# A change to a kernel

A Trainium2 kernel in raw Bass. Each change is traced through the code before it is run; then its result is given, and at the end why.

## The inputs

From the reference program:

~~~python
D_MODEL = 1024
BATCH = 1
SEQ = 512
DEPTH = 2
D_ATTN = 512
ATTN_HEADS = 4
ATTN_QK_DIM = 64
ATTN_V_DIM = 128
Q_BLOCK = 128
REL_BUCKETS = 32
REL_MAX_DISTANCE = 128
SUBLN_EPS = 1e-5
D_HYENA = 512
HYENA_ORDER = 2
HYENA_SHORT_CONV = 3
N_DIRS = 2
FILTER_BANDS = 16
FILTER_EMB = 2 * FILTER_BANDS + 1
FILTER_WIDTH = 64
FAST_DECAY_PCT = 0.3
SLOW_DECAY_PCT = 1.5
DECAY_TARGET = 1e-2
NORM_EPS = 1e-6
FILTER_CH = N_DIRS * HYENA_ORDER * D_HYENA
W_IN_COLS = 4 * D_ATTN + 4 * D_HYENA + 2 * D_MODEL
GDN_HEADS = 4
GDN_DK = 128
GDN_DV = 128
GDN_CHUNK = 64
CONV_K = 4
MLA_HEADS = 8
MLA_Q_LORA = 384
MLA_KV_LORA = 256
MLA_NOPE = 128
MLA_ROPE = 64
MLA_DV = 128
ROPE_THETA = 10000.0
LRU_WIDTH = 512
LRU_BLOCKS = 8
LRU_BW = LRU_WIDTH // LRU_BLOCKS
RG_C = 8.0
RMS_EPS = 1e-6
L2_EPS = 1e-6
GDN_WIDTH = GDN_HEADS * GDN_DV
MLA_WIDTH = MLA_HEADS * MLA_DV
MIX_WIDTH = GDN_WIDTH + MLA_WIDTH + LRU_WIDTH
MLA_QK = MLA_NOPE + MLA_ROPE
IN_WIDTH = sum(IN_SPLITS)
def setup_inputs(seed=0):
    out = dict(first_inputs(seed))
    for name, value in second_inputs(seed + 1).items():
        if name != "x":
            out[name + "_2"] = value
    return out
def setup_inputs(seed=0):
    import zlib
    import numpy as np
    out = dict(_drawn_inputs(seed))
    spreads = {}
    factors = {'conv_b': 6.359,
     'flt_b1': 3.507,
     'flt_b2': 2.712,
     'flt_freq': 8.0,
     'norm_gain_2': 8.0,
     'gdn_out_norm_2': 8.0,
     'mla_q_norm_2': 8.0,
     'mla_kv_norm_2': 8.0,
     'lru_conv_b_2': 4.9,
     'lru_b_r_2': 27.911,
     'lru_b_i_2': 8.0,
     'final_norm_2': 26.775}
    for name, (base, spread) in spreads.items():
        noise = np.random.default_rng([zlib.crc32(name.encode()), seed]).standard_normal(out[name].shape)
        drawn = base * np.exp(spread * noise) if base else spread * noise
        out[name] = __import__('jax').numpy.asarray(drawn.astype(out[name].dtype))
    for name, factor in factors.items():
        out[name] = (out[name] * factor).astype(out[name].dtype)
    return out
~~~

## The kernel

This version passes the check below. Parts that the changes do not touch are left out, as marked.

~~~python
import math
from contextlib import ExitStack
import numpy as np
import concourse.bass as bass
from concourse import mybir
ALU = mybir.AluOpType
ACT = mybir.ActivationFunctionType
AX = mybir.AxisListType
F32 = mybir.dt.float32
F32R = mybir.dt.float32r
P = 128
S = 512
D = 1024
KT = D // P
NT = S // P
DEPTH = 2
# ... lines 17 to 45 left out
SPLIT = ("u", "q", "k", "v", "za", "zh", "gh", "ga", "lx", "gc", "gba", "lz", "mq", "mkv", "gz", "mz",
         "wo", "wo2")
PARTS = {"A0": 0, "M0": 1, "A1": 2, "M1": 3, "B0": 4, "V0": 5, "B1": 6, "V1": 7}
LATE_PARTS = {"M0": 0, "M1": 1, "V0": 2, "V1": 3}
def columns(parts):
    at, n = {}, 0
    for name, k in parts:
        at[name] = n
        n += k
    return at, n
# ... lines 56 to 61 left out
FILTERS_AFTER = {5: (0, (0, 1)), 6: (0, (2, 3)), 9: (1, (0, 1)), 10: (1, (2, 3))}
SPECTRUM_AFTER = 8
BESIDE_HYENA = {
    (0, "ut"): [("q", 0)], (0, "us"): [("q", j) for j in range(1, 4)] + [("k", j) for j in range(4)] + [("v", 0)],
    (0, "iy"): [("v", 1)], (1, "ut"): [],
    (1, "us"): [("v", 2), ("v", 3)] + [("za", j) for j in range(4)] + [("zh", 0), ("zh", 1)],
}
BESIDE_ATTENTION = [[("gh", n)] if n < KT else [("ph", n - KT)] for n in range(H * NT)]
BESIDE_LATENT = [[] for _ in range(MH * NT)]
for _h in range(1, MH):
    BESIDE_LATENT[NT * _h] = [("mz", _h - 1)]
for _h, _n in enumerate((10, 18, 22, 26)):
    BESIDE_LATENT[_n] = [("gz", _h)]
BESIDE_STATE = [[("kn", n)] if n < 4 else [("vv", n - 4)] for n in range(NC_)]
TURN_AT = {1: "vN", 2: "kN"}
BEFORE_HEAD_NORM = [(1,), (2,), (3, 4), (5,), (6, 7)]
def psum_plan():
    jobs = [("ss", "A0")] + [("bias", h, half) for h in range(H) for half in range(2)]
    def transform(kind, l, o):
        return [(kind, l, o, n) for n in range(8)]
    for l in range(DEPTH):
        jobs += [("ss", f"A{l}")] if l else []
        for j in range(12):
            jobs += [("mlp", l, j // 2)] if j in (0, 2, 4) else []
            jobs += [("u", l, j)]
            turn, tbs = FILTERS_AFTER.get(j, (0, ()))
            jobs += [("flt", l, turn, tb, d) for tb in tbs for d in range(DIRS)]
            jobs += transform("fs", l, 0) if j == SPECTRUM_AFTER else []
        for o in range(ORDERS):
            jobs += [("ut", l, o, tb) for tb in range(4)] + [(g, l, j) for g, j in BESIDE_HYENA[o, "ut"]]
            jobs += transform("fs", l, 1) if o == 0 else []
            jobs += transform("us", l, o) + [(g, l, j) for g, j in BESIDE_HYENA[o, "us"]]
            jobs += [("iy", l, o, ct) for ct in range(4)]
            jobs += [(g, l, j) for g, j in BESIDE_HYENA[o, "iy"]] if o == 0 else []
        jobs += [("vt", l, j) for j in range(4)] + [("zh", l, j) for j in range(2, 4)]
        todo = [(h, i) for h in range(H) for i in range(NT)]
        for n, (h, i) in enumerate(todo):
            if n == 0:
                jobs += [("s", l, h, i, 0), ("s", l, h, i, 1)]
            if n + 1 < len(todo):
                jobs += [("s", l, *todo[n + 1], 0), ("s", l, *todo[n + 1], 1)]
            jobs += [(g, l, j) for g, j in BESIDE_ATTENTION[n]]
            jobs += [("wt", l, h, i)] + ([("o", l, h - 1)] if i == 0 and h else [])
        jobs += [("ga", l, 0), ("o", l, H - 1)]
        for h in range(H):
            jobs += [("ga", l, j) for j in BEFORE_HEAD_NORM[h]] + [("os", l, h)]
        jobs += [("ga", l, j) for j in BEFORE_HEAD_NORM[H]]
        jobs += [(g, l, j) for g in ("pa", "wo") for j in range(KT)] + [("ps", l)]
    for l in range(DEPTH):
        jobs += [("ss", f"B{l}")] + [("lx", l, j) for j in range(4)] + [("gc", l, j) for j in range(4)]
        jobs += [("lg", l, j, gate) for j in range(4) for gate in range(2)]
        jobs += [("gc", l, j) for j in range(4, 8)] + [("gba", l)] + [("gc", l, j) for j in range(8, 12)]
        jobs += [("lz", l, j) for j in range(4)] + [("l2", l, 0), ("mq", l, 0), ("l2", l, 1), ("mq", l, 1), ("mq", l, 2)]
        jobs += [("lb", l, j) for j in range(8)] + [("gN", l)]
        jobs += [("gB", l, h, 1) for h in range(H)] + [("mkv", l, 0)]
        jobs += [("gB", l, h, 0) for h in range(H)] + [("mkv", l, 1), ("mkv", l, 2)]
        jobs += [(g, l, tt) for g in ("kk", "qk") for tt in range(NT)]
        jobs += [("qs", l), ("ks", l)] + [("X0", l, tt) for tt in range(NT)]
        for n in range(1, len(LEVELS)):
            jobs += [("P", l, n, tt) for tt in range(NT)] + ([("qr", l, n - 3)] if n >= 3 else [])
            jobs += [(TURN_AT[n], l, tt) for tt in range(NT)] if n in TURN_AT else []
            jobs += [(g, l, n, tt) for tt in range(NT) for g in (("dXT", "dX") if n < len(LEVELS) - 1 else ("dXT",))]
        jobs += [("qr", l, 3)] + [(g, l, tt) for tt in range(NT) for g in ("w", "u_")]
        for ck in range(NC_):
            jobs += [("vn", l, ck), ("qn", l, ck), ("oc", l, ck)] + ([("su", l, ck)] if ck < NC_ - 1 else [])
            jobs += [(g, l, j) for g, j in BESIDE_STATE[ck]]
        jobs += [("kn", l, h) for h in range(4, MH)] + [("on", l)]
        jobs += [("vv", l, h) for h in range(4, MH)] + [("nb", l, h) for h in range(H)]
        todo = [(h, i) for h in range(MH) for i in range(NT)]
        for n, (h, i) in enumerate(todo):
            jobs += ([("ms", l, h, i), ("ms", l, *todo[1])] if n == 0 else [])
            jobs += ([("ms", l, *todo[n + 2])] if n + 2 < len(todo) else [])
            jobs += [(g, l, j) for g, j in BESIDE_LATENT[n]]
            jobs += [("mt", l, h, i)] + ([("mo", l, h - 1)] if i == 0 and h else [])
        jobs += [("mo", l, MH - 1)]
        jobs += [("mz", l, MH - 1)] + [("wo2", l, j) for j in range(KT)]
    return jobs + [("ss", "F")]
def weight_chunks():
    split, direct = [], []
    per = {"pa": 2, "ph": 2, "qr": 2, "qn": 2, "kn": 2, "vv": 2}
# ... lines 142 to 148 stand in the diff
            direct.append((job, (g, l, n + per[g] - 1)))
    return split, direct
# ... lines 151 to 157 stand in the diff
        todo.append((-5 if n < 2 else at[direct[n - 2][1]] + 0.2, "direct", n))
    for l in range(DEPTH):
        todo += [(at["flt", l, 0, 3, 1] + 0.3, "filter weights", l), (at["u", l, 9] + 0.3, "park", l),
                 (at["iy", l, 0, 3] + 0.3, "unpark", l),
                 (at["iy", l, 1, 3] + 0.3, "bias", l), (at["os", l, H - 1] + 0.3, "x in", f"A{l}"),
                 (at["ps", l] + 0.3, "x out", f"A{l}"), (at["mo", l, MH - 1] + 0.4, "x in", f"B{l}")]
        if l:
            todo += [(at["os", l - 1, H - 1] + 0.4, "layer", l), (at["wo2", l - 1, KT - 1] + 0.3, "x out", f"B{l - 1}")]
    todo += [(at["ps", DEPTH - 1] + 0.2, "gate blocks", 0), (at["mo", 0, MH - 1] + 0.3, "gate blocks", 1)]
    return [what for _, *what in sorted(todo)]
NORMS = {"A0": 0, "A1": 1, "B0": 2, "B1": 3, "F": 4}
LV = len(LEVELS)
STEPS = {
    "post_acc": (DEPTH,), "sq_acc": (DEPTH,), "ones": (), "sel": (), "gc_rows": (DEPTH,), "beta_rows": (DEPTH,), "relb": (H,), "sq": (5, KT), "h": (5, KT), "h_hi": (8, KT), "h_lo": (4, KT // 2), "h_lo_odd": (4, KT // 2), "h_rest": (4, KT),
    "post": (DEPTH, KT), "x": (DEPTH, KT // 2), "x_odd": (DEPTH, KT // 2),
    "lam_sums": (DEPTH, 2), "lam_exp": (DEPTH,), "uc_mid": (DEPTH, 12),
    "lmax": (DEPTH, H, NT, 2), "exp": (DEPTH, H, NT, 2), "w": (DEPTH, H, NT), "o_sq": (DEPTH, H), "ya": (DEPTH, H),
    "mlp_arg": (DEPTH, 3), "mlp_sb": (DEPTH, 3), "decay": (DEPTH, ORDERS, 4), "pq1": (DEPTH, ORDERS, 4),
    "hg": (DEPTH, ORDERS), "yeo": (DEPTH, ORDERS, 4), "z_out": (DEPTH, ORDERS, 4), "zh_used": (DEPTH, 4),
    "ga_sig": (DEPTH, 2), "gh_sig": (DEPTH, 2), "gated": (DEPTH, KT), "post_sq": (DEPTH, KT),
    "lx_mid": (DEPTH, 4), "lru_y": (DEPTH,), "loga": (DEPTH, 4), "la": (DEPTH, 4), "lt": (DEPTH, 4), "lv": (DEPTH, 4),
    "lsq": (DEPTH, 4), "lh": (DEPTH, 4), "ga_dt": (DEPTH,), "ga_y": (DEPTH,), "lz_used": (DEPTH, 4),
    "l2_inv": (DEPTH, 2), "on_inv": (DEPTH,), "z_silu": (DEPTH, 3), "kr_rot": (DEPTH,), "kr": (DEPTH,), "gc_mid": (DEPTH, 12),
    "gc_sb": (DEPTH, 12), "decays": (DEPTH,), "l2_sq": (DEPTH, 8), "exp_gc": (DEPTH,),
    "exp_rest": (DEPTH,), "beta_decay": (DEPTH,), "egb": (DEPTH, H), "dexp": (DEPTH, NT), "qg": (DEPTH, H),
    "XT0": (DEPTH, NT), "Mt": (DEPTH, NT), "Mt_next": (DEPTH, LV - 2, NT), "state0": (DEPTH,), "on_sq": (DEPTH, H),
    "cq_sq": (DEPTH, 5), "cq_norm": (DEPTH, 3), "ckv_norm": (DEPTH, 2), "qr_rot": (DEPTH, 4), "qr_sb": (DEPTH, 4),
    "oc_hi": (DEPTH, 4), "oc_rest": (DEPTH, 4), "oa_hi": (DEPTH, 4), "oa_rest": (DEPTH, 4), "wo2_half": (DEPTH, KT),
    "kr_hi": (DEPTH,), "kr_lo": (DEPTH,), "qr_hi": (DEPTH, MH), "qr_lo": (DEPTH, MH), "mmax": (DEPTH, MH, NT), "mp": (DEPTH, MH, NT), "mixed": (DEPTH, 12),
}
def program(nc, t):
    ctx = ExitStack()
    with ctx:
        def sb(name, shape):
            return ctx.enter_context(nc.sbuf_tensor(name, shape, F32))
        def sem(name):
            return ctx.enter_context(nc.semaphore(name))
        h_hi = sb("h_hi", [P, KT, S])
        h_lo = sb("h_lo", [P, KT, S])
        wraw = sb("wraw", [P, 2, CHUNK])
        w_hi = sb("w_hi", [P, 2, CHUNK])
        w_lo = sb("w_lo", [P, 2, CHUNK])
        wdir = sb("wdir", [P, 2, CHUNK])
        con = sb("con", [P, NCON])
        colA = sb("colA", [P, DEPTH, NCOL_A])
        colB = sb("colB", [P, DEPTH, NCOL_B])
        ones = sb("ones", [P, P])
        onecol = sb("onecol", [P, 2 * H])
        rs = sb("rs", [P, S])
        tmp = sb("tmp", [P, 2, S])
        small = sb("small", [P, 64])
        lamv = sb("lamv", [P, 4, 64])
        mlpw = sb("mlpw", [FW, 2 * FW + DIRS * FW])
        mlpc = sb("mlpc", [DIRS * FW, 4])
        heads4 = sb("heads4", [H, DEPTH, 2])
        sel = sb("sel", [PAIR, H * P])
        relb = sb("relb", [BUCKETS, H])
        banks = [ctx.enter_context(nc.psum_tensor(f"bank{i}", [P, 512], F32)) for i in range(8)]
        ARENA = 31360
        with nc.sbuf_tensor("arena", [P, ARENA], F32) as arena:
            pass
        def region(plan):
            at, n = {}, 0
            for name, size in plan:
                at[name] = n
                n += size
            assert n <= ARENA, n
            return at
        def view(at, name, *shape):
            n = int(np.prod(shape))
            a = arena[:, at[name]:at[name] + n]
            if len(shape) == 1:
                return a
            ax = "abcd"[:len(shape)]
            return a.rearrange(f"p ({' '.join(ax)}) -> p {' '.join(ax)}", **dict(zip(ax, shape)))
        HYENA = 16640
        ra = region([("dft", 1280), ("idft", 1024), ("uc", 6144), ("q", 2048), ("k", 2048), ("v", 2048), ("za", 2048)])
        rh = region([("_", HYENA), ("pq", 4096), ("HG", 4096), ("uN", 2048), ("UV", 2048), ("ot", 1024),
                     ("fwo", 512), ("aT", 512)])
        rt = region([("_", HYENA), ("bias", H * SPAN), ("o", 2048), ("L", 2048), ("WT", 4096),
# ... lines 238 to 259 left out
        def typed(name, at, n):
            if at > typed_to[0]:
                sb(f"under_{name}", [P, at - typed_to[0]])
            typed_to[0] = at + n
            return sb(name, [P, n])
        typed_to = [0]
        def tiles8(at):
            return arena[:, at:at + KT * S].rearrange("p (k s) -> p k s", k=KT)
        rb = region([("oa", 2048), ("oc", 2048), ("mq", 1536), ("mkv", 1024), ("kr", 512), ("v", 2048), ("lt", 2048),
                     ("kbe", 2048), ("XT", 2048), ("X", 2048), ("q", 2048), ("k", 2048), ("qg", 2048), ("at", 2048),
# ... lines 270 to 276 left out
        dtm, ltm = view(rb, "at", 4, H, P), view(rb, "lt", 4, H, P)
# ... lines 278 to 295 left out
        hs.update({"A1": hs["A0"], "B0": hs["A0"], "F": hs["B1"]})
        lu, lr, li, la, lbb = (view(rb, n, 4, S) for n in ("lt", "XT", "X", "qg", "at"))
# ... lines 298 to 335 left out
        split, direct = weight_chunks()
        SPLIT_AT = {job: n for n, job in enumerate(split)}
# ... lines 338 to 341 left out
        def count(name, *index):
            n = 0
            for i, size in zip(index, STEPS[name], strict=True):
                n = n * size + NORMS.get(i, i)
# ... lines 346 to 350 left out
        def after(name, *index):
            return steps[name], count(name, *index)
# ... lines 353 to 364 left out
        def _(sp):
# ... lines 366 to 371 left out
            for kind, n in load_order():
                if kind == "split":
                    if n >= 2:
                        sp.wait_ge(lo_done, n - 1)
                    f = KT * width(split[n])
# ... lines 377 to 429 left out
                elif kind == "x out":
# ... lines 431 to 434 left out
                    else:
                        sp.wait_ge(*read("wo2", l, KT - 1))
# ... lines 437 to 443 left out
        def _(pe):
# ... lines 445 to 457 left out
            def split_tile(*job, parts=None, ps=None):
                n = SPLIT_AT[job]
                wd = width(job)
                hi, lo = (part[:, n % 2, 0:KT * wd].rearrange("p (k n) -> p k n", k=KT) for part in (w_hi, w_lo))
                begun = ps is not None
                if not begun:
                    ps = take(*job)
                pe.wait_ge(hi_done, n + 1)
                for k in range(KT):
                    if parts:
                        pe.wait_ge(*after("h_hi", PARTS[parts], k))
                    mm(ps[0:wd, 0:S], hi[:, k, :].bitcast(F32R), h_hi[:, k, :].bitcast(F32R), start=k == 0 and not begun,
                       stop=False)
                if parts:
                    pe.wait_ge(lo_done, n + 1)
                    for k in range(KT):
                        mm(ps[0:wd, 0:S], lo[:, k, :].bitcast(F32R), h_hi[:, k, :].bitcast(F32R), start=False, stop=False)
                for k in range(KT):
                    if parts:
                        pe.wait_ge(*after("h_lo_odd" if k % 2 else "h_lo", LATE_PARTS[parts], k // 2))
                    ins = mm(ps[0:wd, 0:S], hi[:, k, :].bitcast(F32R), h_lo[:, k, :].bitcast(F32R), start=False,
                             stop=bool(parts) and k == KT - 1)
                if not parts:
                    pe.wait_ge(lo_done, n + 1)
                    for k in range(KT):
                        ins = mm(ps[0:wd, 0:S], lo[:, k, :].bitcast(F32R), h_hi[:, k, :].bitcast(F32R), start=False,
                                 stop=k == KT - 1)
                ins.then_inc(filled(*job), 1)
            def split_pair(first, second, parts):
                n = SPLIT_AT[first]
# ... lines 488 to 491 left out
                for k in range(KT):
                    pe.wait_ge(*after("h_hi", PARTS[parts], k))
# ... lines 494 to 496 left out
                for ps, hi, lo, job in pair_:
                    for k in range(KT):
                        pe.wait_ge(*after("h_rest", parts, k))
# ... lines 500 to 518 left out
            for l in range(DEPTH):
# ... lines 520 to 538 left out
                def tile(g, j):
                    if g in SPLIT:
                        split_tile(g, l, j)
# ... lines 542 to 563 left out
                for j in range(12):
# ... lines 565 to 568 left out
                    elif j > 1:
                        split_tile("u", l, j)
                    if j == 5:
                        pe.wait_ge(*after("mlp_sb", l, 2))
                    turn, tbs = FILTERS_AFTER.get(j, (0, ()))
# ... lines 574 to 660 left out
                for j in range(KT):
                    split_tile("wo", l, j, parts=None if j else f"M{l}")
                column_sums(("ps", l), [(hs["A0"][:, 0, :], ("post_acc", l))])
            for l in range(DEPTH):
# ... lines 665 to 667 left out
                def tile(g, j=None):
                    if g in SPLIT:
                        split_tile(*((g, l) if j is None else (g, l, j)))
# ... lines 671 to 695 left out
                for j in range(2, 4):
                    split_tile("lx", l, j)
# ... lines 698 to 810 left out
                pe.wait_ge(*after("qg", l, H - 1))
                pe.wait_ge(*after("ckv_norm", l, 1))
                pe.wait_ge(*read("qk", l, NT - 1))
                for ck in range(NC_):
                    tt, off = ck // 2, CH * (ck % 2)
                    part = slice(off, off + CH)
                    pe.wait_ge(*(read("su", l, ck - 1) if ck else after("state0", l)))
                    ps = take("vn", l, ck)
                    for h in range(H):
                        ins = mm(ps[part, h * P:(h + 1) * P], wT[:, tt, h, part], st[:, ck % 2, h, :],
                                 start=True, stop=True)
                    ins.then_inc(filled("vn", l, ck), 1)
                    tile("qn", ck)
                    out = take("oc", l, ck)
                    for h in range(H):
                        mm(out[:, h * CH:(h + 1) * CH], st[:, ck % 2, h, :], qg[:, h, ck * CH:(ck + 1) * CH],
                           start=h == 0, stop=False)
                    pe.wait_ge(*read("vn", l, ck))
                    if ck < NC_ - 1:
                        ps = take("su", l, ck)
                        for h in range(H):
                            ins = mm(ps[:, h * P:(h + 1) * P], kg[part, tt, h, :], vnew[part, tt % 2, h, :],
                                     start=True, stop=True)
                        ins.then_inc(filled("su", l, ck), 1)
                    for h in range(H):
                        ins = mm(out[:, h * CH:(h + 1) * CH], vnew[part, tt % 2, h, :], dtm[part, tt, h, part],
                                 start=False, stop=h == H - 1)
                    ins.then_inc(filled("oc", l, ck), 1)
                    for g, j in BESIDE_STATE[ck]:
                        if g == "vv":
                            values_tile(j)
                        else:
                            tile(g, j)
                for h in range(4, MH):
                    tile("kn", h)
                row_sums(("on", l), [onsq[:, h, :] for h in range(H)], [("on_sq", l, h) for h in range(H)])
                for h in range(4, MH):
                    values_tile(h)
                for h in range(H):
                    ps = take("nb", l, h)
                    if h == 0:
                        pe.wait_ge(*after("on_inv", l))
                    broadcast(ps, h, 0).then_inc(filled("nb", l, h), 1)
                def mscores(h, i):
                    n = (i + 1) * P
                    ps = take("ms", l, h, i)
                    mm(ps[:, 0:n], qn[:, h, i * P:(i + 1) * P], kn[:, h, 0:n], start=True, stop=False)
                    if i == 0:
                        pe.wait_ge(*after("kr_lo", l))
                        pe.wait_ge(*after("qr_lo", l, h))
                    turned = qr_parts[:, h, i * P:(i + 1) * P].bitcast(F32R)
                    mm(ps[:, 0:n], turned, kr_parts[:, 0, 0:n].bitcast(F32R), start=False, stop=False)
                    mm(ps[:, 0:n], turned, kr_parts[:, 1 + h % 2, 0:n].bitcast(F32R),
                       start=False, stop=True).then_inc(filled("ms", l, h, i), 1)
                def mturn(h, i):
                    ps = take("mt", l, h, i)
                    pe.wait_ge(*after("mp", l, h, i))
                    for kb in range(i + 1):
                        ins = nc.tensor.transpose(ps[:, kb * P:(kb + 1) * P], pm[:, (NT * h + i) % 3, kb * P:(kb + 1) * P], ident)
                    ins.then_inc(filled("mt", l, h, i), 1)
                def mvalues(h):
                    ps = take("mo", l, h)
                    pe.wait_ge(*read("mt", l, h, NT - 1))
                    for kb in range(NT):
                        ins = mm(ps[:, kb * P:S], vn[:, h, kb * P:(kb + 1) * P], PT[:, h % 2, kb, kb * P:S],
                                 start=kb == 0, stop=kb == NT - 1)
                    ins.then_inc(filled("mo", l, h), 1)
                todo = [(h, i) for h in range(MH) for i in range(NT)]
                pe.wait_ge(*read("vv", l, MH - 1))
                mscores(*todo[0])
                mscores(*todo[1])
                for n, (h, i) in enumerate(todo):
                    if n + 2 < len(todo):
                        mscores(*todo[n + 2])
                    for g, j in BESIDE_LATENT[n]:
                        tile(g, j)
                    mturn(h, i)
                    if i == 0 and h:
                        mvalues(h - 1)
                mvalues(MH - 1)
# ... lines 891 to 897 stand in the diff
                    pe.wait_ge(hi_done, n + 1)
                    for k, (part, rest, part_made, rest_made) in enumerate(own):
                        if j == 0:
                            pe.wait_ge(*after(*part_made))
                        mm(ps[:, 0:S], hi[:, k, :].bitcast(F32R), part.bitcast(F32R), start=k == 0, stop=False)
                    pe.wait_ge(lo_done, n + 1)
                    for k, (part, rest, part_made, rest_made) in enumerate(own):
                        mm(ps[:, 0:S], lo[:, k, :].bitcast(F32R), part.bitcast(F32R), start=False, stop=False)
                    for k, (part, rest, part_made, rest_made) in enumerate(own):
                        if j == 0:
# ... lines 908 to 914 stand in the diff
            a = nc.scalar.activation
            steps_done = [0]
            def link(ins):
                steps_done[0] += 1
                ins.then_inc(act_step, 1)
                act.wait_ge(act_step, steps_done[0])
            act.dma_start(onehot, t["onehot"]).then_inc(bias_in, 16)
            act.dma_start(relb[:, :], t["rel_bias"]).then_inc(bias_in, 16)
            def split_weights(n):
# ... lines 924 to 940 stand in the diff
                link(a(small[:, 60:61], small[:, 4:5], ACT.Sqrt))
            def squares(ph, x_done):
                if ph in ("B1", "F"):
                    load_roots()
                for k in range(KT):
                    if ph in ("B1", "F"):
                        await_split("wo2", NORMS[ph] - 3, k)
                    act.wait_ge(*x_done(k))
                    a(hs[ph][:, k, :], xs[ph][:, k, :], ACT.Square).then_inc(up("sq", ph, k), 1)
                    act.wait_ge(*after("sq", ph, k))
            def root(job, n, eps, dst=rs[:, :]):
                act.wait_ge(*full(*job))
                a(dst, bank(*job)[:, 0:S], ACT.Sqrt, scale=1.0 / n, bias=eps).then_inc(release(*job), 1)
                act.wait_ge(*read(*job))
            act.wait_ge(*after("ones"))
            load_roots()
            squares("A0", lambda k: (x_first[k // 4], 16))
            root(("ss", "A0"), D, EPS6)
            split_weights(0)
            for h in range(H):
                for half in range(2):
                    act.wait_ge(*full("bias", h, half))
                    a(wide[:, h, half * 512:half * 512 + 512], bank("bias", h, half)[:, :], ACT.Copy).then_inc(release("bias", h, half), 1)
            split_weights(1)
            act.wait_ge(const_in, 16 * NCONST)
            a(sel[:, :].bitcast(F32R), sel_raw, ACT.Copy).then_inc(up("sel"), 1)
            for l in range(DEPTH):
                ph = f"A{l}"
                ca = lambda name, n=0: colA[:, l, COL_A[name] + n:COL_A[name] + n + 1]
                if l:
                    squares(ph, lambda k: after("x_odd" if k % 2 else "x", l - 1, k // 2))
                    root(("ss", ph), D, EPS6)
                parts_hi(ph, hs[ph], lambda k: after("h", ph, k))
                def keep(g, j):
                    dst = {"q": qA, "k": kA, "v": vA, "gh": PH, "ga": PA}[g]
                    await_split(g, l, j)
                    a(dst[:, j, :], bank(g, l, j)[:, 0:S], ACT.Copy, scale=0.125 if g == "q" else 1.0).then_inc(release(g, l, j), 1)
                    act.wait_ge(*read(g, l, j))
                def conv_mid(j):
                    await_split("u", l, j)
                    a(uc[:, j, :], bank("u", l, j)[:, 0:S], ACT.Identity, scale=ca("cw", 12 + j),
                      bias=ca("cb", j)).then_inc(up("uc_mid", l, j), 1)
                act.wait_ge(*after("mlp_arg", l, 0))
                a(aT[0:FW, :], aT[0:FW, :], ACT.Sin).then_inc(up("mlp_sb", l, 0), 1)
                def decays(turn, tbs):
                    if tbs[0] == 0:
                        act.wait_ge(delta_in, 64 * l + 32 * (turn + 1))
                        link(a(delta, delta, ACT.Abs))
                    for tb in tbs:
                        if tb >= 2:
                            act.wait_ge(*after("pq1", l, turn, tb - 2))
                        elif turn:
                            act.wait_ge(*after("hg", l, 0))
                        a(fls[tb % 2][:, 0:2, :], delta, ACT.Exp,
                          scale=con[:, CON["t"] + tb:CON["t"] + tb + 1]).then_inc(up("decay", l, turn, tb), 1)
                def filter_twos(turn):
                    if turn:
                        act.wait_ge(*after("hg", l, 0))
                    for part in range(2):
                        act.wait_ge(*full("fs", l, turn, 2 * part + 1))
                        a(tmp[:, part, :], bank("fs", l, turn, 2 * part + 1)[:, :], ACT.Copy).then_inc(release("fs", l, turn, 2 * part + 1), 1)
                        act.wait_ge(*read("fs", l, turn, 2 * part + 1))
                for j in range(12):
                    if j in (2, 4):
                        act.wait_ge(*after("mlp_arg", l, j // 2))
                        span_ = FW * (DIRS if j == 4 else 1)
                        a(aT[0:span_, :], aT[0:span_, :], ACT.Sin).then_inc(up("mlp_sb", l, j // 2), 1)
                    if j == 5:
                        decays(0, (0, 1))
                    conv_mid(j)
                    if j == 6:
                        decays(0, (2, 3))
                    if j == SPECTRUM_AFTER:
                        filter_twos(0)
                    if j == 9:
                        decays(1, (0, 1))
                    if j == 10:
                        decays(1, (2, 3))
                act.wait_ge(*after("lam_sums", l, 1))
                a(small[:, 12:14], small[:, 10:12], ACT.Exp).then_inc(up("lam_exp", l), 1)
# ... lines 1021 to 1133 left out
            for l in range(DEPTH):
                ph = f"B{l}"
                cb = lambda name, n=0: colB[:, l, COL_B[name] + n:COL_B[name] + n + 1]
                squares(ph, lambda k: read("wo2", l - 1, k) if l else
# ... lines 1138 to 1341 left out
                parts_hi(f"V{l}", ob, lambda k: after("mixed", l, 4 + k))
            squares("F", lambda k: read("wo2", DEPTH - 1, k))
            root(("ss", "F"), D, EPS6)
        @block.vector
        def _(dve):
# ... lines 1347 to 1390 left out
            for l in range(DEPTH):
# ... lines 1392 to 1456 left out
                for j in range(12):
# ... lines 1458 to 1462 left out
                    turn, tbs = FILTERS_AFTER.get(j, (0, ()))
# ... lines 1464 to 1558 left out
                        v.tensor_tensor(PH[:, j, :], bank("ph", l, j)[:, 0:S], PH[:, j, :], ALU.mult).then_inc(release("ph", l, j), 1)
# ... lines 1560 to 1596 left out
            for l in range(DEPTH):
# ... lines 1598 to 1881 left out
                lo_odd(f"V{l}", ob)
                dve.wait_ge(x_in, 16 * (DEPTH + l + 1))
                for k in range(KT):
                    dve.wait_ge(*full("wo2", l, k))
                    v.tensor_tensor(xs["F"][:, k, :], xs["F"][:, k, :], bank("wo2", l, k)[:, 0:S], ALU.add).then_inc(release("wo2", l, k), 1)
                    dve.wait_ge(*read("wo2", l, k))
# ... lines 1888 to 1892 left out
        def _(pool):
            starts = {}
            for l in range(DEPTH):
                for ph, src, job in ((f"M{l}", PA, ("wo", l, 0)), (f"V{l}", ob, ("wo2a", l, 0))):
                    starts[SPLIT_AT[job] + 2] = ph, src
# ... lines 1898 to 1908 left out
            for n in range(len(split)):
                for l in range(DEPTH):
                    if n == SPLIT_AT["mz", l, 0] + 2:
                        next_blocks(l)
                    if n == SPLIT_AT[(("u", 1, 0), ("lx", 0, 0))[l]] + 2:
# ... lines 1914 to 1920 left out
                f = KT * width(split[n])
# ... lines 1922 to 1971 left out
def kernel(**inputs):
# ... lines 1973 to 1978 left out
    def table(*parts):
        return np.stack([np.concatenate([cols(f(l)) for f in parts], 1) for l in range(DEPTH)], 1)
    w2 = x["w_in_2"]
    widths = (512, 512, 512, 4, 4, 512, QL, KVL, ROPE, 1024, 512, 512)
    cut = dict(zip(("gq", "gk", "gv", "gb", "ga", "gz", "mq", "mkv", "mkr", "mz", "lx", "lz"),
                   np.split(w2, np.cumsum(widths)[:-1], axis=-1)))
# ... lines 1985 to 1988 left out
    first = dict(zip(("q", "k", "v", "za", "u", "zh", "ga", "gh"),
                     np.split(x["w_in"], np.cumsum((512, 512, 512, 512, 1536, 512, 1024))[:].tolist(), axis=-1)))
# ... lines 1991 to 1994 left out
    whole.update(pa=x["w_pa"], ph=x["w_ph"], wo=x["w_out"], qn=uq[..., :P].reshape(DEPTH, QL, -1),
                 qr=uq[..., P:].reshape(DEPTH, QL, -1), kn=ukv[..., :P].reshape(DEPTH, KVL, -1),
                 vv=ukv[..., P:].reshape(DEPTH, KVL, -1))
    whole["wo2"] = np.concatenate([x["w_out_2"][:, 1536:], x["w_out_2"][:, :1536]], 1)
# ... lines 1999 to 2002 left out
    split, direct = weight_chunks()
    halves = {"wo2a": slice(0, D), "wo2": slice(D, 2 * D)}
    w_split = np.stack([chunk("wo2" if job[0] == "wo2a" else job[0], job[1], job[2] if len(job) > 2 else 0,
                              rows=halves.get(job[0], slice(None))) for job in split])
# ... lines 2007 to 2047 left out
~~~

## The check

Each version is built for the chip and then run in the instruction-level simulator with its race detector on. The run must end, and the outputs must be finite and agree with the reference within bounds. A version can fail by a data race, a semaphore race, a deadlock, NaN or inf, wrong values, a read of memory that it has not written, or a refusal by the build. The simulator fills memory that was never written with NaN and refuses most reads of bytes that still belong to an earlier tile.

## Change 1, to the kernel above

~~~diff
--- before.py
+++ after.py
@@ -142,7 +142,7 @@
     for job in psum_plan():
         g, l, n = job[0], job[1], job[-1]
         if g == "wo2":
-            split.append(("wo2a", l, n))
+            split += [("wo2a", l, m) for m in {0: (0, 1), 1: ()}.get(n, (n,))]
         if g in SPLIT:
             split.append(job)
         if g in per and n % per[g] == 0:
@@ -151,7 +151,7 @@
 def load_order():
     at = {job: n for n, job in enumerate(psum_plan())}
     split, direct = weight_chunks()
-    at.update({("wo2a", l, j): at["wo2", l, j] - 0.05 for l in range(DEPTH) for j in range(KT)})
+    at.update({("wo2a", l, j): at["wo2", l, max(j, 2) if j != 1 else 0] - (0.03 if j == 1 else 0.05) for l in range(DEPTH) for j in range(KT)})
     todo = [(-9, "layer", 0), (-7, "transforms", 0), (-6, "bias rows", 0)]
     todo += [(at[split[n - 4]] + 0.1 if n >= 4 else -10 if n < 2 else -8, "split", n) for n in range(len(split))]
     for n in range(len(direct)):
@@ -891,7 +891,7 @@
                 tile("mz", MH - 1)
                 own = [(oc_hi[:, j, :], oc_rest[:, j, :], ("oc_hi", l, j), ("oc_rest", l, j)) for j in range(4)] + \
                       [(oa_hi[:, j, :], oa_rest[:, j, :], ("oa_hi", l, j), ("oa_rest", l, j)) for j in range(4)]
-                for j in range(KT):
+                def own_half(j):
                     ps = take("wo2", l, j)
                     n = SPLIT_AT["wo2a", l, j]
                     hi, lo = (part[:, n % 2, :].rearrange("p (k n) -> p k n", k=KT) for part in (w_hi, w_lo))
@@ -908,7 +908,12 @@
                             pe.wait_ge(*after(*rest_made))
                         ins = mm(ps[:, 0:S], hi[:, k, :].bitcast(F32R), rest.bitcast(F32R), start=False, stop=False)
                     ins.then_inc(up("wo2_half", l, j), 1)
-                    split_tile("wo2", l, j, parts=None if j else f"V{l}", ps=ps)
+                    return ps
+                begun = own_half(0), own_half(1)
+                split_tile("wo2", l, 0, parts=f"V{l}", ps=begun[0])
+                split_tile("wo2", l, 1, ps=begun[1])
+                for j in range(2, KT):
+                    split_tile("wo2", l, j, ps=own_half(j))
             column_sums(("ss", "F"), [(hs["F"][:, 0, :], ("sq_acc", 1))])
         @block.scalar
         def _(act):
@@ -924,17 +929,22 @@
                 act.wait_ge(raw_in[n % 2], 16 * (n // 2 + 1))
                 f = KT * width(split[n])
                 a(w_hi[:, n % 2, 0:f].bitcast(F32R), wraw[:, n % 2, 0:f], ACT.Copy).then_inc(hi_done, 1)
+            def follow_half(l, j):
+                act.wait_ge(*after("wo2_half", l, j))
+                if SPLIT_AT["wo2a", l, j] + 2 < len(split):
+                    split_weights(SPLIT_AT["wo2a", l, j] + 2)
             def await_split(*job):
                 if job[0] == "wo2":
-                    n = SPLIT_AT[("wo2a", *job[1:])] + 2
-                    act.wait_ge(*after("wo2_half", *job[1:]))
-                    if n < len(split):
-                        split_weights(n)
+                    l, j = job[1:]
+                    for m in {0: (1,), 1: ()}.get(j, (j,)):
+                        follow_half(l, m)
                 act.wait_ge(*full(*job))
                 if SPLIT_AT[job] + 2 < len(split):
                     split_weights(SPLIT_AT[job] + 2)
             def parts_hi(ph, src, wait):
                 for k in range(KT):
+                    if ph[0] == "V" and k == 4:
+                        follow_half(int(ph[1]), 0)
                     act.wait_ge(*wait(k))
                     a(h_hi[:, k, :].bitcast(F32R), src[:, k, :], ACT.Copy).then_inc(up("h_hi", PARTS[ph], k), 1)
             def load_roots():
~~~

### Trace

1. The diff, hunk by hunk.
- `weight_chunks`: the order of `split`. The jobs `wo2a 0` and `wo2a 1` are both appended before `wo2 0`, none before `wo2 1`, and one before each later `wo2`. This touches the slots `n % 2` of `wraw`, `w_hi` and `w_lo`.
- `load_order`: the times `at["wo2a", l, j]`, hence the order of DMAs on the SP queue.
- PE: `own_half(0)` and `own_half(1)` run first, then `split_tile` 0 and 1, then pairs for 2..7. Two PSUM banks are open at once.
- ACT: a new `follow_half`, and `await_split` changed for `wo2`.
- ACT: `parts_hi` for `V{l}` calls `follow_half(l, 0)` before k = 4.

2. The chunk numbering. Let b be `SPLIT_AT["wo2a", l, 0]`.
- The job `wo2 0` appends a0 and a1, then itself; `wo2 1` appends itself only; `wo2 2` appends a2 and itself.
- So b = a0, b+1 = a1, b+2 = w0, b+3 = w1, b+4 = a2, b+5 = w2, b+6 = a3, b+7 = w3, up to b+15 = w7.
- Before it came `mz 7` at b-1 and `mz 6` at b-2, since `BESIDE_LATENT[28]` is `mz 6` and `gz 3` stands at 26.
- PE consumes in the order a0, a1, w0, w1, a2, w2, which is the order of `split`. Each pair of neighbours has different slots. The numbering agrees with PE.

3. Does ACT make the high parts in ascending n, each after chunk n-2 was consumed?
- `await_split("mz", l, 6)` splits b, and `await_split("mz", l, 7)` splits b+1.
- In `parts_hi("V")` at k = 4, `follow_half(l, 0)` waits for `wo2_half` of 0 and splits b+2 over a0's slot.
- `await_split("wo2", l, 0)` follows half 1 and splits b+3, then waits for full `wo2 0` and splits b+4.
- `await_split("wo2", l, 1)` follows nothing, waits for full `wo2 1` and splits b+5.
- For j = 2: half 2, split b+6; full, split b+7. The last, j = 7: half 7 splits b+16 and full splits b+17, each if below `len(split)`.
- Ascending, and every overwrite follows the PE increment for the chunk it replaces, `ins.then_inc(up("wo2_half", l, j), 1)` or `ins.then_inc(filled(*job), 1)`. The Trainium skill's page on TensorE says that matmuls start and complete in program order, so that last increment covers the earlier matmuls of the half.

4. Can the new wait inside `parts_hi` close a cycle with PE?
- `own_half(0)` needs `hi_done` and `lo_done` for b, and the parts of `oc` and `oa`. None of the waits printed there asks for `h_hi` of `V{l}`; those waits stand in `split_tile` with `parts=f"V{l}"`, issued later.
- Pool's `starts` key is `SPLIT_AT[job] + 2` = b+2, now w0 rather than a1. PE needs `lo_done` of b+3 in `split_tile("wo2", l, 0, ...)`, after all eight `h_hi` waits. ACT can supply those once half 0 is done. The body of Pool's start is left out, but no printed line closes a cycle here.

5. PSUM: do two open groups disturb each other?
- `ps = take("wo2", l, j)` is called for 0 and then 1, in the plan's order, with `begun = ps is not None` keeping the later matmuls at `start=False`. The two jobs are neighbours in the plan and nothing reads between. The bank mapping in `take` is left out; eight banks are declared. The printed lines show no shared bank.

6. Now the load times. Let T be `at["wo2", l, 0]`, so `at["wo2", l, j]` = T + j. The index expression is `max(j, 2) if j != 1 else 0`.
- j = 0: `max(0, 2)` is 2, so a0 gets T + 2 - 0.05 = T + 1.95.
- j = 1: the index is 0, so a1 gets T - 0.03.
- j = 2: T + 1.95. j = 3: T + 2.95. j = 7: T + 6.95.
Thus a0, which is consumed first, carries a time after w1's T + 1. Does that time matter?

7. The load key is `at[split[n - 4]] + 0.1`:
- b+3 (w1): `split[b-1]` = `mz 7`, at T - 1, key T - 0.9.
- b+4 (a2): `split[b]` = a0, key T + 2.05.
- b+5 (w2): `split[b+1]` = a1, key T + 0.07.
- b+6 (a3): `split[b+2]` = w0, key T + 0.1.
- b+7 (w3): `split[b+3]` = w1, key T + 1.1.
- b+8 (a4): `split[b+4]` = a2, key T + 2.05.
`sorted(todo)` therefore gives b+3, b+5, b+6, b+7, b+4, b+8. Chunk b+4 is loaded after b+5, b+6 and b+7.

8. Is an out-of-order load only a delay? SP runs `for kind, n in load_order():` and, for a split, `sp.wait_ge(lo_done, n - 1)`.
- For b+5 it waits for `lo_done` >= b+4, which is chunks 0..b+3 finished. Those are loaded, so nothing here prevents it.
- For b+6 it waits for `lo_done` >= b+5, which counts chunk b+4 as finished.
- Chunk b+4 cannot finish: ACT's `split_weights(b+4)` waits on `raw_in[n % 2]` for `16 * (n // 2 + 1)`, and the load that would raise that semaphore to this value stands behind b+6 on the same SP stream.
- Could another load on that parity satisfy it? The slot of b+4 is shared with b+2 (the previous count) and b+6 (the blocked one). Neither can.
- Could `lo_done` reach b+5 by a later chunk? Pool's loop is `for n in range(len(split))`, ascending, so chunk b+5 comes after b+4. PE's own `pe.wait_ge(lo_done, n + 1)` relies on that same count.

9. The cycle is SP at b+6 -> `lo_done` of b+4 -> Pool and ACT on b+4 -> `raw_in` of b+4 -> SP, behind b+6. It arises in layer 0 and does not depend on timing. With the former keys the loads ascended: a0 at T - 0.05 gave T + 0.05, then w0 at T + 0.1, then a1 at T + 0.95 + 0.1.

10. Remaining places. After b+8 the keys ascend again: b+9 takes w2's T + 2.1 and b+10 takes a3's T + 3.05. The host's `w_split` is stacked by `for job in split`, so the data follow the new numbering.

11. Weighing. The reorder on PE and ACT is consistent, and no race appears in the printed lines. The time given to `wo2a 0` puts the load of chunk b+4 behind that of b+6, whose wait needs b+4. The forecast is a certain deadlock in the output projection of the first B layer, before any output can be compared.

Verdict before the run: it deadlocks (chance of passing: 3 in 100).

### Result

The version deadlocked.

~~~text
DeadlockException: Deadlock detected!
simulate(): machine quiescent with 54 timeline(s) still parked — deadlock:
  core 0 I-12874: parked on SemWait { wait: SyncWait { sync_type: semaphore, id: 203, ant_name: Some("raw_in1"), wait_mode: sem_ge_imm, wait_value: Some(1248), wait_reg: None }, receive_overhead_ns: 8 }
  core 0 I-17038: parked on SemWait { wait: SyncWait { sync_type: semaphore, id: 107, ant_name: Some("sq"), wait_mode: sem_ge_imm, wait_value: Some(25), wait_reg: None }, receive_overhead_ns: 11 }
  core 0 I-18736: parked on SemWait { wait: SyncWait { sync_type: semaphore, id: 206, ant_name: Some("hi_done"), wait_mode: sem_ge_imm, wait_value: Some(156), wait_reg: None }, receive_overhead_ns: 35 }
[cut]
~~~

## Trying a fix

Steps 7 to 9 found it. The first B layer has b = 151, so chunk 155 is b+4: `raw_in1` 1248 is 16 * 78, and `hi_done` 156 is Pool's wait for chunk 155. `sq` 25 belongs to B1. The list is cut. `wo2a 0` needs T - 0.05.

~~~diff
--- before.py
+++ after.py
@@ -152,5 +152,5 @@
     at = {job: n for n, job in enumerate(psum_plan())}
     split, direct = weight_chunks()
-    at.update({("wo2a", l, j): at["wo2", l, max(j, 2) if j != 1 else 0] - (0.03 if j == 1 else 0.05) for l in range(DEPTH) for j in range(KT)})
+    at.update({("wo2a", l, j): at["wo2", l, j if j != 1 else 0] - (0.03 if j == 1 else 0.05) for l in range(DEPTH) for j in range(KT)})
     todo = [(-9, "layer", 0), (-7, "transforms", 0), (-6, "bias rows", 0)]
     todo += [(at[split[n - 4]] + 0.1 if n >= 4 else -10 if n < 2 else -8, "split", n) for n in range(len(split))]
~~~

Chunks b+4 to b+8 now get the keys T + 0.05, T + 0.07, T + 0.1, T + 1.1 and T + 2.05, so each load stands behind its predecessor in both layers. PE, ACT and the numbering keep the new order. The remaining risk is a second fault hidden by the first, in the left-out start of Pool or the bank mapping. The printed waits close no cycle, so a pass is likely. Chance of passing: 88 in 100.

The patched version passed the check.

The run confirms that with the load keys ascending again the version passes in the simulator; the patched version was not run on a chip. The patch cures the fault and gives up nothing of the change: the order of the two halves on PE and ACT stays. "`wo2a 0` needs T - 0.05" is too narrow: any time above T - 1 and below T - 0.03 keeps these keys ascending.

## Why change 1 failed

The rule comes from the SP stream, which walks `for kind, n in load_order():` and runs `sp.wait_ge(lo_done, n - 1)` before the load of chunk n. That load must not stand ahead of the load of any chunk up to n - 2. Before the change each `wo2a` time lay 0.05 below its own `wo2` time, so the keys ascended. The same waits would hang a chip (not run): the Trainium skill's debugging page lists unsatisfiable semaphore waits as a cause of hangs.

The trace in hindsight. Steps 6 to 8 decided it: the time of a0, the load order that follows from it, and the wait of SP at b+6. Recounted with b = 151, the blocked load is that of chunk 157, waiting for `lo_done` >= 156.

The result settles that the cycle is in layer 0, as step 9 said. The patched version, which differs from the failing one only in the load times, settles for the simulator the doubts of steps 4 and 5, which rested on left-out lines: Pool's start body and the bank mapping in `take`.

To carry over. When a change renumbers chunks that a sequential queue loads in sorted key order, compute the keys of the neighbouring chunks and check that no chunk n is loaded ahead of a chunk up to n - 2 (keys that ascend in n are enough), because a wait such as `sp.wait_ge(lo_done, n - 1)` counts every chunk up to n - 2 as already loaded and finished.
